# A change to a kernel

A Trainium2 kernel in raw Bass. Each change is traced through the code before it is run; then its result is given, and at the end why.

## The inputs

From the reference program:

~~~python
D_MODEL = 1024
BATCH = 1
SEQ = 256
DEPTH = 2
HEAD_DIM = 64
ROT_DIM = HEAD_DIM // 4
ROPE_THETA = 500000.0
NORM_EPS = 1e-6
Q_BLOCK = 128
D_FF = 2816
NEG_INF = -1e30
A_GROUPS = 4
A_CHUNK = 128
A_WIDTH = A_GROUPS * HEAD_DIM
B_HEADS = 12
B_KV_HEADS = 3
B_WIDTH = B_HEADS * HEAD_DIM
B_KV_WIDTH = B_KV_HEADS * HEAD_DIM
CMP_LEN = 32
CMP_STRIDE = 16
CMP_HIDDEN = 256
SLC_BLOCK = 64
SLC_TOPN = 8
WINDOW = 512
N_BRANCH = 3
FORCE_SCORE = 1e4
C_HEADS = 8
C_WIDTH = C_HEADS * HEAD_DIM
IDX_HEADS = 4
IDX_DIM = 32
IDX_ROT = IDX_DIM // 4
DSA_TOPK = 256
D_HEADS = 8
D_WIDTH = D_HEADS * HEAD_DIM
MOBA_BLOCK = 256
MOBA_TOPK = 3
EVEN_SPLITS = (2 * A_WIDTH, B_WIDTH) + (B_KV_WIDTH,) * 6 + (B_HEADS * N_BRANCH,)
ODD_SPLITS = (C_WIDTH, HEAD_DIM, HEAD_DIM, IDX_HEADS * IDX_DIM, IDX_DIM, IDX_HEADS, D_WIDTH, D_WIDTH, D_WIDTH)
EVEN_IN = sum(EVEN_SPLITS)
ODD_IN = sum(ODD_SPLITS)
MIX_OUT = A_WIDTH + B_WIDTH
N_EVEN = (DEPTH + 1) // 2
N_ODD = DEPTH // 2
DEPTH_2 = 1
def setup_inputs(seed=0):
    out = dict(first_inputs(seed))
    for name, value in second_inputs(seed + 1).items():
        if name != "x":
            out[name + "_2"] = value
    return out
def setup_inputs(seed=0):
    import zlib
    import numpy as np
    out = dict(_drawn_inputs(seed))
    spreads = {}
    factors = {'ev_cmp_pos_k': 4.312,
     'g_mix_2': 3.409,
     'w1_2': 3.445,
     'w2_2': 3.109,
     'a0_2': 3.999,
     'k_k_2': 62.1,
     'k_a_2': 2.902,
     'lnx_g_2': 58.16,
     'lnx_b_2': 40.218,
     'b_rgate_2': 34.49,
     'b_igate_2': 18.587,
     'g_ffn_2': 2.749,
     'b_rg_2': 6.04,
     'b_re_2': 27.786,
     'g_final_2': 28.014,
     'conv_b_2': 7.695,
     'b_ada_f_2': 3.105}
    for name, (base, spread) in spreads.items():
        noise = np.random.default_rng([zlib.crc32(name.encode()), seed]).standard_normal(out[name].shape)
        drawn = base * np.exp(spread * noise) if base else spread * noise
        out[name] = jnp.asarray(drawn.astype(out[name].dtype))
    for name, factor in factors.items():
        out[name] = (out[name] * factor).astype(out[name].dtype)
    return out
~~~

## The kernel

This version passes the check below. Parts that the changes do not touch are left out, as marked.

~~~python
from contextlib import ExitStack
import numpy as np
import concourse.bass as bass
from concourse import mybir
ALU = mybir.AluOpType
ACT = mybir.ActivationFunctionType
F32 = mybir.dt.float32
F32R = mybir.dt.float32r
I32 = mybir.dt.int32
U32 = mybir.dt.uint32
AX = mybir.AxisListType
P = 128
T = 256
# ... lines 14 to 56 left out
    ("sgu_wT", 512), ("sgu_n", 256), ("w2k", 128), ("w2v", 128), ("pos_k", 16), ("pos_v", 16),
    ("lw1", 512), ("la1", 512), ("lg1", 1024), ("lw2", 512), ("la2", 512), ("lg2", 512),
    ("wr", 512), ("wi", 512), ("wre", 288), ("bre", 36),
]
# ... lines 61 to 67 stand in the diff
        out[n] = (at, w)
        at += w
    return out, at
COFF, NCOL = offsets(COLS)
KOFF, NCON = offsets(CONSTS)
def const_array():
    a = np.zeros((P, NCON), np.float32)
    def put(n, v):
        o, w = KOFF[n]
        a[:v.shape[0], o:o + w] = v.reshape(v.shape[0], w)
    i = np.arange(P)
    put("ident", np.eye(P))
    put("ones", np.ones((P, P)))
    put("bones", (i[:, None] // 64 == i[None, :] // 64) * 1.0)
    put("triT", (i[:, None] <= i[None, :]) * 1.0)
    tri = np.where(i[None, :] <= i[:, None], 0.0, NEG)
    put("madd0", tri)
    put("madd1", np.concatenate([np.zeros((P, P)), tri], 1))
    t = i[:, None, None] + 128 * np.arange(2)[None, :, None]
    ok = (np.arange(15)[None, None, :] * 16 + 31) <= t
    put("cm01", ok * 1.0)
    put("cmadd", np.where(ok, 0.0, NEG))
    inv = np.float32(500000.0) ** (-np.arange(0, 16, 2, dtype=np.float32) / np.float32(16))
# ... lines 91 to 101 stand in the diff
        self.eng, self.seen, self.count, self.last = eng, {}, {}, None
    def wait_ge(self, sem, value):
        if self.seen.get(id(sem), 0) < value:
            self.seen[id(sem)] = value
            self.eng.wait_ge(sem, value)
    def up(self, sem):
        self.count[id(sem)] = self.count.get(id(sem), 0) + 1
        self.last = (sem, self.count[id(sem)])
        return sem, 1
# ... lines 111 to 120 left out
    place, before, user, cyc = [], [], {}, 0
# ... lines 122 to 131 left out
def build(nc, W, S, K, XI, POS, OUT):
    with ExitStack() as ctx:
# ... lines 134 to 140 left out
        at = {order[i]: n for n, i in enumerate(split_slots)}
# ... lines 142 to 182 left out
        ps = ctx.enter_context(nc.psum_tensor("ps", [P, 8, 512], F32))
        d_pos, d_x, d_cons, d_cols, d_mats, d_out = signals("d_pos d_x d_cons d_cols d_mats d_out")
        d_ring = signals("d_ring0 d_ring1 d_ring2 d_ring3")
        (v_own,) = signals("v_own")
# ... lines 187 to 201 left out
        p_pp, p_tm, v_tm, a_tm, v_pb, p_gm, v_gm4, v_tt = signals("p_pp p_tm v_tm a_tm v_pb p_gm v_gm4 v_tt")
        p_n1, a_n1, p_n2, v_n2, a_av, a_wt, p_sa, v_sa, a_sa, v_un = signals("p_n1 a_n1 p_n2 v_n2 a_av a_wt p_sa v_sa a_sa v_un")
        a_gm, p_un, v_ya, v_mg, a_mh, v_ml = signals("a_gm p_un v_ya v_mg a_mh v_ml")
        v_yc, a_ys, v_yv, a_yr, v_yn, p_yt = signals("v_yc a_ys v_yv a_yr v_yn p_yt")
        v_wk, a_wk, p_wk = signals("v_wk a_wk p_wk")
# ... lines 207 to 217 left out
        def KC(n, a=None, b=None):
            o, w = KOFF[n]
            a, b = (0, w) if a is None else (a, b)
            return cons[:, o + a:o + b]
        ident = KC("ident")
# ... lines 223 to 233 left out
            def get(n):
                for sg_ in segs:
                    if sg_[1] - sg_[0] >= n:
                        sg_[0] += n
                        return AR[:, sg_[0] - n:sg_[0]]
                raise AssertionError((n, segs))
# ... lines 240 to 268 left out
        def lo(n):
            return WL[:, split_place[n], :]
        def act_split(act, q, *ns):
            for n in ns:
                i = split_slots[n]
                for c in range(4):
# ... lines 275 to 278 left out
                    act.activation(hi(n)[:, c * 512:c * 512 + 512], ring[:, i % RING, c * 512:c * 512 + 512], ACT.Copy).then_inc(*q.up(a_wh))
        def dve_split(v, q, *ns):
            for n in ns:
                i = split_slots[n]
                for c in range(4):
                    s = slice(c * 512, c * 512 + 512)
                    q.wait_ge(a_wh, 4 * n + c + 1)
                    ins = v.tensor_tensor(lo(n)[:, s], ring[:, i % RING, s], hi(n)[:, s].bitcast(F32), ALU.subtract)
                    if c == 3:
                        ins.then_inc(*q.up(v_wl))
        def mm3(pe, out, ah, al, bh, bl, start, stop, skip=False):
            pe.matmul(out, ah, bh, start=start, stop=False, skip_group_check=skip)
            pe.matmul(out, ah, bl, start=False, stop=False, skip_group_check=skip)
            return pe.matmul(out, al, bh, start=False, stop=stop, skip_group_check=skip)
# ... lines 293 to 297 left out
        def pe_row(pe, q, n, bank):
            for th in range(2):
                m = pe.matmul(ps[:, bank, th * 128:th * 128 + 128], KC("ones"), DG[:, n + th, :], start=True, stop=True)
            m.then_inc(*q.up(p_row))
        def dve_diag(v, q, n, r):
            v.tensor_tensor(DG[:, n:n + 2, :], ident.unsqueeze(1).broadcast_to([P, 2, 128]), r.unsqueeze(2).broadcast_to([P, 2, 128]), ALU.mult).then_inc(*q.up(v_sq))
# ... lines 304 to 315 left out
        def act_two_norms(act, q, x, shift):
# ... lines 317 to 323 left out
            for i in range(4):
                for k in (2 * i, 2 * i + 1):
                    ins = act.activation(TMP[:, k, :], XT[:, k, :], ACT.Copy, scale=g12[:, k:k + 1])
# ... lines 327 to 330 left out
            for i in range(4):
# ... lines 332 to 336 left out
                act.activation(HH[:, 2 * i:2 * i + 2, :], SQ[:, 2 * i:2 * i + 2, :], ACT.Copy).then_inc(*q.up(a_hh))
        def dve_two_gains(v, q, gain):
            v.memset(on2[:, :, 0:1], 1.0).then_inc(*q.up(v_sq))
            v.tensor_tensor(g12, gain, C("nf"), ALU.mult).then_inc(*q.up(v_own))
            v.tensor_tensor(on2[:, :, 1:2], C("nf").unsqueeze(2), C("nf").unsqueeze(2), ALU.mult).then_inc(*q.up(v_sq))
        def dve_two_norms(v, q):
# ... lines 343 to 355 left out
            for i in range(5):
                if i < 4:
                    q.wait_ge(a_sq, 28 + i + 1)
                    q.wait_ge(p_row, 1)
                    v.tensor_tensor(SQ[:, 2 * i:2 * i + 2, :], TMP[:, 2 * i:2 * i + 2, :], ps[:, 5, 0:T].unsqueeze(1).broadcast_to([P, 2, T]), ALU.mult).then_inc(*q.up(v_xn))
# ... lines 361 to 367 left out
        def pe_last_norm(pe, q):
            q.wait_ge(v_oa, PASSES)
            for k in range(8):
                q.wait_ge(a_sq, 36 + k // 2 + 1)
                for th in range(2):
                    m = pe.matmul(ps[:, 6 + th, 0:1], SQ[:, k, th * 128:(th + 1) * 128], KC("ones", 0, 1), start=k == 0, stop=k == 7)
# ... lines 374 to 376 left out
        def act_last_norm(act, q, x, gain, shift):
# ... lines 378 to 383 left out
            for i in range(4):
                for k in (2 * i, 2 * i + 1):
                    ins = act.activation(SQ[:, k, :], XT[:, k, :], ACT.Copy, scale=gain[:, k:k + 1])
# ... lines 387 to 392 left out
        def dve_last_norm(v, q):
# ... lines 394 to 397 left out
            for i in range(4):
# ... lines 399 to 401 left out
                v.tensor_tensor(x, x, ps[:, 5, 0:T].unsqueeze(1).broadcast_to([P, 2, T]), ALU.mult).then_inc(*q.up(v_xn))
# ... lines 403 to 407 left out
        def pe_late_norm(pe, q, tag, columns=False):
# ... lines 409 to 416 left out
        def act_late_norm(act, q, tag, x, gain, before=(), between=(), columns=False):
# ... lines 418 to 443 left out
        def dve_late_norm(v, q, tag, before=(), between=(), columns=False):
# ... lines 445 to 518 left out
        def act_units(act, q, tag, extra=None):
            n, h0, d0 = 11, half0(tag), down0(tag)
            for i in range(2 * n):
# ... lines 522 to 528 left out
                act.activation(AH[:, si, :], AF[:, si, 0, :], ACT.Copy).then_inc(*q.up(a_ah))
# ... lines 530 to 532 left out
        def dve_units(v, q, tag, extra=None):
            n, h0, d0 = 11, half0(tag), down0(tag)
            for i in range(2 * n):
# ... lines 536 to 540 left out
                v.tensor_tensor(AF[:, si], ps[:, b, :].rearrange("p (a t) -> p a t", a=2), RS[:, :].unsqueeze(1).broadcast_to([P, 2, T]), ALU.mult).then_inc(*q.up(v_gu))
# ... lines 542 to 678 left out
        def act_proj_tile(act, q, tag, t, Z):
# ... lines 680 to 684 left out
            act.activation(Z[:, 1, 512 * g:512 * g + w], ps[:, banks[t], 0:w], ACT.Copy, scale=RC[:, 1:2]).then_inc(*q.up(a_z))
# ... lines 686 to 723 left out
        def copy_heads(eng, q, dst, n, g0, banks, parity, rows=128):
            for i in range(0, n, 4):
# ... lines 726 to 733 left out
                else:
                    eng.activation(o, s, ACT.Copy).then_inc(*q.up(a_hT))
# ... lines 736 to 758 left out
        def act_masks(act, q):
            act.activation(mkI, ident, ACT.Copy).then_inc(*q.up(a_mk))
            act.activation(mkC, KC("madd0"), ACT.Copy).then_inc(*q.up(a_mk))
# ... lines 762 to 815 left out
        def act_turn(act, q, items, i, i0, ch0, PT):
# ... lines 817 to 819 left out
            act.activation(PT[:, i % 2, 0:512], ps[:, 4, :], ACT.Copy).then_inc(*q.up(a_pt))
# ... lines 821 to 849 left out
        def pe_attention(pe, q, items, i0, s0, PT, free, side=iter(())):
# ... lines 851 to 889 left out
        def act_proj_out(act, q, s):
            for n in range(4):
                oh, ol, x = o_parts(n)
                q.wait_ge(p_ot, 4 * s + n + 1)
                act.activation(oh, x, ACT.Copy).then_inc(*q.up(a_oh))
# ... lines 895 to 899 left out
        def pe_proj_res(pe, q, tag, b0, done, bank, behind=None):
# ... lines 901 to 927 left out
        get = carve((4096, RB))
        eZ = get(2 * 2468).rearrange("p (a n) -> p a n", a=2)
        kct = [AR[:, o:o + T] for o in [RB + 18432 + i * T for i in range(5)] + [RB + 9728]]
        get = carve((RB, RB + 4096))
# ... lines 932 to 934 left out
        get = carve((RB + 9984, RB + 14336), (RB + 18432, NAR - 640))
# ... lines 936 to 939 left out
        get = carve((0, 4096), (RB + 4096, RB + 8192), (RB + 14336, RB + 18432))
# ... lines 941 to 1016 left out
        def act_even_side(act, q):
# ... lines 1018 to 1024 left out
            for a in range(2):
                q.wait_ge(p_ct, a + 1)
                act.activation(pct[:, a], ps[:, 7, 0:384].rearrange("p (g t) -> p g t", g=3), ACT.Copy).then_inc(*q.up(a_ct))
# ... lines 1028 to 1030 left out
        def dve_even_side(v, q):
# ... lines 1032 to 1057 left out
            def before(a):
                pv = pc[:, a, :, 0:15]
                q.wait_ge(p_cs, a + 1)
                v.scalar_tensor_tensor(out=pv, in0=ps[:, (7, 5)[a], 0:180].rearrange("p (h n) -> p h n", h=12), scalar=0.125,
                                       in1=KC("cmadd", 15 * a, 15 * a + 15).unsqueeze(1).broadcast_to([P, 12, 15]), op0=ALU.mult, op1=ALU.add).then_inc(*q.up(v_own))
# ... lines 1063 to 1065 left out
                v.tensor_tensor(pv, pv, cst[:, 0, a, :].unsqueeze(2).broadcast_to([P, 12, 15]), ALU.subtract).then_inc(*q.up(v_cm))
            def behind(a):
# ... lines 1068 to 1075 left out
                v.tensor_tensor(pv, pv, KC("cm01", 15 * a, 15 * a + 15).unsqueeze(1).broadcast_to([P, 12, 15]), ALU.mult).then_inc(*q.up(v_cp))
# ... lines 1077 to 1084 left out
            for a in range(2):
                for n, (h0, h1) in enumerate(((0, 8), (8, 12))):
                    q.wait_ge(p_co, 2 * a + n + 1)
                    q.own()
                    v.tensor_tensor(ctmp[:, 0:h1 - h0, :], ps[:, 7, 0:64 * (h1 - h0)].rearrange("p (h d) -> p h d", d=64),
                                    cst[:, 1, a, h0:h1].unsqueeze(2).broadcast_to([P, h1 - h0, 64]), ALU.mult).then_inc(*q.up(v_co))
# ... lines 1091 to 1135 left out
        def act_kct(act, q, i):
# ... lines 1137 to 1139 left out
            act.activation(kct[i][0:64, :], ps[0:64, KT_BANKS[i], 0:T], ACT.Copy).then_inc(*q.up(a_kt))
# ... lines 1141 to 1160 left out
        def dve_even_early(v, q):
# ... lines 1162 to 1174 left out
            for w, pn in enumerate(("pos_k", "pos_v")):
                for h in range(3):
# ... lines 1177 to 1179 left out
                    pv = C(pn).unsqueeze(2)
# ... lines 1181 to 1196 left out
        def pe_even(pe, q):
# ... lines 1198 to 1209 left out
            def free(q, i):
# ... lines 1211 to 1214 left out
            pe_attention(pe, q, even_items, 0, 0, ePT, free, pe_even_side(pe, q))
# ... lines 1216 to 1223 left out
        def dve_even(v, q):
# ... lines 1225 to 1231 left out
            v.tensor_tensor(sw, sw, KC("triT").unsqueeze(1).broadcast_to([P, 4, 128]), ALU.mult).then_inc(*q.up(v_ev))
# ... lines 1233 to 1236 left out
            def finish(v, q, item, o, r):
# ... lines 1238 to 1241 left out
                if br == 0:
                    v.tensor_tensor(z, o, r.unsqueeze(2).broadcast_to([P, 4, 64]), ALU.mult).then_inc(*q.up(v_o))
                else:
                    v.tensor_tensor(otmp, o, r.unsqueeze(2).broadcast_to([P, 4, 64]), ALU.mult).then_inc(*q.up(v_o))
# ... lines 1246 to 1254 left out
        def pool_even(pool, q):
            z_done(q, 0, 3)
            for a in range(2):
                for w in range(2):
                    src = eZ[:, a, 1152 + 192 * w:1152 + 192 * (w + 1)].rearrange("p (h d) -> p h d", h=3)
                    pool.tensor_copy(kv2[:, a, w], src.unsqueeze(2).broadcast_to([P, 3, 2, 64])).then_inc(*q.up(g_kv))
            q.wait_ge(p_kt, 6)
            q.wait_ge(v_ev, 1)
            for a in range(2):
                for w in range(2):
                    src = eZ[:, a, 768 + 192 * w:768 + 192 * (w + 1)].rearrange("p (h d) -> p h d", h=3)
                    pool.tensor_copy(kv2[:, a, w], src.unsqueeze(2).broadcast_to([P, 3, 2, 64])).then_inc(*q.up(g_kv))
# ... lines 1267 to 1270 left out
        get = carve((4096, RB))
        oZ = get(2 * 2340).rearrange("p (a n) -> p a n", a=2)
        get = carve((RB, RB + 4096), (RB + 8192, RB + 14336))
        oQD, oKD, oQC = [get(8 * 128).rearrange("p (n t) -> p n t", n=8) for _ in range(3)]
        oKC = get(2 * 128).rearrange("p (n t) -> p n t", n=2)
        get = carve((0, 4096), (RB + 4096, RB + 8192), (RB + 14336, RB + 18432))
# ... lines 1277 to 1293 left out
        def half64(h):
            return slice(64 * (h % 2), 64 * (h % 2) + 64)
# ... lines 1296 to 1308 left out
        def pe_odd_early(pe, q):
# ... lines 1310 to 1316 left out
            for th in range(2):
                nk = 128 * (th + 1)
                for h in range(4):
                    r = slice(32 * (h % 2), 32 * (h % 2) + 32)
# ... lines 1321 to 1338 left out
        def pe_odd(pe, q):
            q.wait_ge(v_z, 9)
            pe_proj_tile(pe, q, "odin", 8)
            def free(q, i):
# ... lines 1343 to 1354 left out
            pe_attention(pe, q, odd_items, ITEMS0, SECONDS0, oPT, free, pe_odd_side(pe, q))
# ... lines 1356 to 1371 left out
        def topk(v, q):
            for th in range(2):
# ... lines 1374 to 1384 left out
                v.tensor_tensor(ms, w_, KC("madd%d" % th), ALU.add).then_inc(*q.up(v_ix))
                yield
        def dve_odd_early(v, q, chosen_first):
# ... lines 1388 to 1396 left out
            for th in range(2):
# ... lines 1398 to 1410 left out
                v.tensor_tensor(w_, w_, KC("madd%d" % th), ALU.add).then_inc(*q.up(v_own))
# ... lines 1412 to 1429 left out
        def dve_odd(v, q, chosen_rest):
            dve_proj_tile(v, q, "odin", 8, oZ)
            def finish(v, q, item, o, r):
                br, th, heads = item[0], item[1], item[2]
                h0 = heads[0] + 8 * br
                v.tensor_tensor(Oh[:, th, h0:h0 + 4, :], o, r.unsqueeze(2).broadcast_to([P, 4, 64]), ALU.mult).then_inc(*q.up(v_o))
            dve_attention(v, q, odd_items, ITEMS0, CHUNKS0, oPT, finish, dve_odd_side(v, q, chosen_rest))
        get = carve((4096, RB + 4096))
        RKV = get(12 * T).rearrange("p (c t) -> p c t", c=12)
        XG = get(8 * T + 12)
        XB = XG[:, 0:4 * (T + 3)].rearrange("p (c t) -> p c t", c=4)
        GB = XG[:, 4 * (T + 3):8 * T + 12].rearrange("p (c t) -> p c t", c=4)
# ... lines 1442 to 1451 stand in the diff
        AI = get(4 * T).rearrange("p (c t) -> p c t", c=4)
        GG = get(4 * T).rearrange("p (c t) -> p c t", c=4)
        lr = get(T)
# ... lines 1455 to 1460 left out
        GM = get(16 * 512).rearrange("p (i n) -> p i n", i=16)
# ... lines 1462 to 1465 left out
        KKn = AR[:, 2048:3072].rearrange("p (c t) -> p c t", c=4)
        PPe, mid, emid = small[:, 472:476], small[:, 476:484].rearrange("p (c j) -> p c j", j=2), small[:, 484:488]
        TM = {nm: x.rearrange("p c t -> p (c t)").rearrange("p (j c t) -> p j c t", j=2, c=4)
# ... lines 1469 to 1480 stand in the diff
        pv45 = ps[:, 4:6, :].rearrange("p b (c t) -> p (b c) t", c=2)
        LORAS = (("lw1", "lw2", 64, LW, xm), ("la1", "la2", 64, AI, xk), ("lg1", "lg2", 128, GG, xm))
        def half_bank(b0, c):
            return ps[:, b0 + c // 2, (c % 2) * T:(c % 2) * T + T]
        def bank4(b):
            return ps[:, b, :].rearrange("p (w t) -> p w t", w=4)
        def mi(h, j):
            return 8 * (h // 4) + 4 * (h % 2) + 2 * (h // 2 % 2) + j
        def TT(i):
# ... lines 1490 to 1495 stand in the diff
                q.wait_ge(v_wl, n + 1)
                if g < 4:
                    q.wait_ge(v_x, 20 + b + 1)
# ... lines 1499 to 1502 left out
                for j in range(2):
                    for k in range(8):
                        c = slice(k * 256 + j * 128, k * 256 + j * 128 + 128)
                        q.wait_ge(v_hl, 4 * SPLIT_NORM["mix2"] + k // 2 + 1)
                        m = mm3(pe, ps[:, b, j * T:(j + 1) * T], hi(n)[:, c], lo(n)[:, c], HH[:, k, :], HL[:, k, :], k == 0, k == 7)
# ... lines 1508 to 1572 left out
        def pe_heads_sum(pe, q, src):
            for c in range(4):
                m = pe.matmul(half_bank(4, c), KC("bones"), src[:, c, :], start=True, stop=True)
            m.then_inc(*q.up(p_wk))
        def pe_second(pe, q):
# ... lines 1578 to 1605 left out
            q.wait_ge(v_pb, 4)
            for c2, way in ((0, 0), (0, 1), (2, 0), (2, 1)):
                for c in (c2, c2 + 1):
                    for j in range(2):
# ... lines 1610 to 1616 stand in the diff
                q.wait_ge(a_gm, 4)
                if n == 4:
                    q.wait_ge(v_tm, 1)
                for c in range(4):
                    m = pe.transpose(ps[:, 4 + n % 4, c * 128:(c + 1) * 128], x[:, c, :], ident)
                m.then_inc(*q.up(p_tm))
            q.wait_ge(v_n2, 4)
            for c in range(4):
                for j in range(2):
                    for r in range(2):
# ... lines 1627 to 1629 left out
                        pe.matmul(ps[:, b, 0:128], AI[r0:r0 + 64, c, 128 * j:128 * j + 128], rr[:, 128:256], start=True, stop=True, skip_group_check=True)
                        pe.matmul(ps[:, b, 128:384], Kr[r0:r0 + 64, c, 128 * j:128 * j + 128], rr, start=True, stop=True, skip_group_check=True).then_inc(*q.up(p_gm))
# ... lines 1632 to 1637 left out
            q.wait_ge(a_gm, 20)
            for n in range(1, 7):
                for s in range(4):
                    q.wait_ge(v_n2, 4 * n - 4 + s + 1)
# ... lines 1642 to 1649 stand in the diff
                    q.wait_ge(v_gm4, 4)
                    for h in range(8):
                        for j in range(2):
                            i = mi(h, j)
                            m = pe.matmul(ps[:, 4 + 2 * (i // 8), (i % 8) * 64:(i % 8) * 64 + 64], GM[:, i, 256:384], TM["v"][:, j, h // 2, 64 * (h % 2):64 * (h % 2) + 64],
                                          start=True, stop=True)
                    m.then_inc(*q.up(p_wk))
                for s in range(4):
                    e = 4 * n - 4 + s
# ... lines 1659 to 1674 stand in the diff
                r0, c = 64 * (h % 2), h // 2
                pe.matmul(ps[r0:r0 + 64, 6, c * 64:c * 64 + 64], TM["k"][:, 0, c, r0:r0 + 64], TM["v"][:, 0, c, r0:r0 + 64], start=h < 2, stop=False, skip_group_check=True)
            def out(h, j):
                return ps[:, 5 + 2 * (h % 2), (h // 2) * 64:(h // 2) * 64 + 64] if j else ps[:, 4, h * 64:h * 64 + 64]
            def v_out(j):
                for h in range(8):
                    pe.matmul(out(h, j), GM[:, mi(h, j), 384:512], TM["v"][:, j, h // 2, 64 * (h % 2):64 * (h % 2) + 64],
                              start=h < 1 + j, stop=False, skip_group_check=True)
            def sa_out(j):
                for h in range(8):
# ... lines 1685 to 1692 stand in the diff
            for h in range(8):
                pe.matmul(ps[:, 1 + h % 2, (h // 2) * 64:(h // 2) * 64 + 64], TT(mi(h, 1)), AV[:, mi(h, 1), :], start=h < 2, stop=False, skip_group_check=True)
            q.wait_ge(v_sa, 1)
            for h in range(8):
                r0, c = 64 * (h % 2), h // 2
                m = pe.matmul(ps[r0:r0 + 64, 6, c * 64:c * 64 + 64], TM["b"][:, 0, c, r0:r0 + 64], SA[:, 0, h, :], start=False, stop=True, skip_group_check=True)
            m.then_inc(*q.up(p_un))
            for h in range(8):
                r0, c = 64 * (h % 2), h // 2
                m = pe.matmul(ps[r0:r0 + 64, 3, c * 128:c * 128 + 128], TM["a"][:, 1, c, r0:r0 + 64], TT(mi(h, 1)), start=True, stop=True, skip_group_check=True)
# ... lines 1703 to 1706 left out
            for h in range(8):
                r0, c = 64 * (h % 2), h // 2
                m = pe.matmul(ps[:, 1 + h % 2, c * 64:c * 64 + 64], WT[r0:r0 + 64, c, :], UT[r0:r0 + 64, c, :], start=False, stop=True, skip_group_check=True)
            m.then_inc(*q.up(p_sa))
            v_out(1)
            for h in range(8):
                r0, c = 64 * (h % 2), h // 2
                pe.matmul(out(h, 1), GXt[r0:r0 + 64, c, 1, 1, :], UT[r0:r0 + 64, c, :], start=False, stop=False, skip_group_check=True)
            q.wait_ge(a_sa, 1)
            sa_out(1)
            for j in range(2):
                q.wait_ge(v_yn, j + 1)
                for c in range(4):
                    m = pe.transpose(ps[:, 3 * j, c * 128:(c + 1) * 128], YC[:, j, c * 128:(c + 1) * 128], ident)
# ... lines 1721 to 1723 left out
        def act_second(act, q):
# ... lines 1725 to 1728 left out
            for n, (w1, w2, r, dst, mix) in enumerate(LORAS):
# ... lines 1730 to 1732 left out
                act.activation(lr[0:r, :], ps[0:r, 4, 0:T], (ACT.Tanh, ACT.Copy, ACT.Sigmoid)[n]).then_inc(*q.up(a_l1))
                q.wait_ge(p_l2, n + 1)
                for c in range(4):
                    if n < 2:
                        act.activation(dst[:, c, :], half_bank(5, c), ACT.Sigmoid, bias=C(("w0", "a0")[n], c, c + 1)).then_inc(*q.up(a_l2))
                    else:
                        act.activation(dst[:, c, :], half_bank(5, c), ACT.Copy).then_inc(*q.up(a_l2))
                if n == 0:
                    q.wait_ge(v_wk, 1)
                    act.activation(GR, GR, ACT.Tanh).then_inc(*q.up(a_wk))
            q.wait_ge(v_wk, 2)
            act.activation(A_, A_, ACT.Sqrt).then_inc(*q.up(a_wk))
            act.activation(GR, GR, ACT.Sqrt).then_inc(*q.up(a_wk))
            q.wait_ge(v_wk, 5)
            act.activation(d4, d4, ACT.Sqrt).then_inc(*q.up(a_wk))
            q.wait_ge(v_wk, 7)
            act.activation(emid, mid[:, :, 1], ACT.Exp)
            act.activation(LW, LW, ACT.Exp).then_inc(*q.up(a_wk))
            act.activation(PP, CU, ACT.Exp).then_inc(*q.up(a_wk))
# ... lines 1752 to 1759 stand in the diff
            for n in range(16):
                c, j, r = n // 4, n // 2 % 2, n % 2
                q.wait_ge(p_gm, 4 + n + 1)
                act.activation(GM[:, mi(2 * c + r, j), 128:512], ps[:, 2 * r + j, 0:384], ACT.Copy).then_inc(*q.up(a_gm))
# ... lines 1764 to 1770 stand in the diff
            act.activation(warm, epsc, ACT.Sqrt)
            q.wait_ge(p_wk, 4)
            act.activation(WT, bank4(3), ACT.Copy).then_inc(*q.up(a_wt))
            q.wait_ge(p_sa, 2)
            act.activation(SA[:, 1].rearrange("p (c r) v -> p c r v", r=2), ps[:, 1:3, 0:256].rearrange("p r (c v) -> p c r v", c=4), ACT.Copy).then_inc(*q.up(a_sa))
            for j in range(2):
                q.wait_ge(v_yc, j + 1)
                act.activation(YS[:, j, :], YC[:, j, :], ACT.Square).then_inc(*q.up(a_ys))
                q.wait_ge(v_yv, j + 1)
                act.activation(gst[:, 1, j, :], gst[:, 1, j, :], ACT.Sqrt).then_inc(*q.up(a_yr))
            for n in range(4):
                q.wait_ge(v_mg, n + 1)
                act.activation(OH[:, 2 * n:2 * n + 2, :], MG[:, 2 * n:2 * n + 2, :], ACT.Copy).then_inc(*q.up(a_mh))
        def dve_second(v, q):
# ... lines 1785 to 1801 left out
            q.wait_ge(a_wk, 1)
# ... lines 1803 to 1819 left out
            q.wait_ge(a_wk, 3)
# ... lines 1821 to 1840 left out
            q.wait_ge(a_wk, 4)
# ... lines 1842 to 1847 left out
            for c in range(4):
                ins = v.tensor_tensor_scan(CU[:, c, :], KC("seg"), LW[:, c, :], 0.0, ALU.mult, ALU.add)
# ... lines 1850 to 1854 left out
            for c in range(4):
                ins = v.tensor_tensor(CUj[:, c], CUj[:, c], mid[:, c, :].unsqueeze(2).broadcast_to([P, 2, 128]), ALU.subtract)
# ... lines 1857 to 1864 left out
            q.wait_ge(a_wk, 7)
# ... lines 1866 to 1870 left out
            ins.then_inc(*q.up(v_own))
            v.tensor_tensor(AI, KKn, AI, ALU.mult).then_inc(*q.up(v_own))
            q.own()
            v.tensor_tensor(AI, AI, CU, ALU.mult).then_inc(*q.up(v_own))
# ... lines 1875 to 1902 stand in the diff
                                      zcol.unsqueeze(2).broadcast_to([P, 4, 384])).then_inc(*q.up(v_gm4))
                if n == 2:
                    q.wait_ge(a_l2, 12)
# ... lines 1906 to 1913 left out
            v.tensor_tensor(UT, ps[:, 6, 0:256].rearrange("p (c v) -> p c v", c=4), PPe.unsqueeze(2).broadcast_to([P, 4, 64]), ALU.mult).then_inc(*q.up(v_un))
# ... lines 1915 to 1920 left out
            def spread(k, j):
                return per_head(k, j).unsqueeze(3).broadcast_to([P, 4, 2, 64])
            def norm_mean(j):
# ... lines 1924 to 1928 left out
                v.tensor_tensor(heads(YC[:, j, :]), y_out(j), spread(0, j), ALU.add).then_inc(*q.up(v_yc))
            def norm_var(j):
                q.wait_ge(a_ys, j + 1)
                v.tensor_reduce(gst[:, 1, j, :], YS[:, j, :].rearrange("p (h v) -> p h v", h=8), AX.X, ALU.add).then_inc(*q.up(v_own))
# ... lines 1933 to 1937 left out
                v.tensor_tensor(heads(YC[:, j, :]), heads(YC[:, j, :]), spread(1, j), ALU.mult).then_inc(*q.up(v_yn))
            def norm_out(j):
                t = slice(128 * j, 128 * j + 128)
                q.own()
                q.wait_ge(p_yt, j + 1)
                v.tensor_tensor(Y[:, :, t], bank4(3 * j), GG[:, :, t], ALU.mult).then_inc(*q.up(v_own))
# ... lines 1944 to 1951 left out
            for n in range(4):
                c = slice(2 * n, 2 * n + 2)
# ... lines 1954 to 1959 left out
        get = carve((8192, RB))
# ... lines 1961 to 2014 left out
        def dve_shift(v, q):
            v.tensor_tensor(wsh, C("wre").rearrange("p (k n) -> p k n", k=8), shift2.unsqueeze(2).broadcast_to([P, 8, 36]), ALU.mult).then_inc(*q.up(v_lc))
        def pe_shift(pe, q):
            q.wait_ge(v_lc, 1)
            q.wait_ge(v_ml, 4)
            for k in range(8):
                m = pe.matmul(ps[:, 7, 64:100], KC("ones"), wsh[:, k, :], start=k == 0, stop=k == 7)
# ... lines 2022 to 2025 left out
        def pe_pair(pe, q, p):
# ... lines 2027 to 2035 left out
            for th in range(2):
                for kk in range(2):
                    o = kk * T + th * 128
                    m = pe.matmul(ps[:, 6 + th, 0:1], SX[:, o:o + 128], KC("ones", 0, 1), start=2 * p + kk == 0, stop=2 * p + kk == 7)
            if p == 3:
                m.then_inc(*q.up(p_ss))
            for th in range(2):
                for kk in range(2):
                    w = 2 * th + kk
                    m = pe.transpose(ps[:, p, w * 128:(w + 1) * 128], SQ[:, 2 * p + kk, th * 128:(th + 1) * 128], ident)
            m.then_inc(*q.up(p_xt))
        def act_pair(act, q, p):
            q.wait_ge(*xr("wout2")(p))
            for k in (2 * p, 2 * p + 1):
                ins = act.activation(SQ[:, k, :], XT[:, k, :], ACT.Copy, scale=gm[:, 8 + k:9 + k])
# ... lines 2051 to 2054 left out
        def pe_routing(pe, q):
            q.wait_ge(v_mr, 3)
            for a in range(2):
                m = pe.matmul(ps[0:32, 6, 0:1], sel2[:, a, :], KC("ones", 0, 1), start=a == 0, stop=a == 1)
            m.then_inc(*q.up(p_mr))
            q.wait_ge(a_mr, 1)
            tri, cb = KC("triT"), CB[0:32, :]
            for n, parts in enumerate((((tri, 0),), ((KC("ones"), 0), (tri, 1)), (), ())):
                o = 128 + 32 * n
                for i, (w, a) in enumerate(parts):
                    pe.matmul(ps[:, 6, o:o + 32], w, sel2[:, a, :], start=n == 0 and i == 0, stop=False, skip_group_check=True)
                if n < 3:
                    m = pe.matmul(ps[:, 6, o + 1:o + 32], cb, tri[0:32, 0:31], start=False, stop=True, skip_group_check=True)
                else:
                    m = pe.matmul(ps[:, 6, o:o + 32], cb, tri[0:32, 0:32], start=False, stop=True, skip_group_check=True)
# ... lines 2070 to 2085 left out
        def pe_slots(pe, q):
# ... lines 2087 to 2093 left out
            for j in range(4):
                for a in range(2):
                    m = pe.transpose(ps[:, 6 + j // 2, (j % 2) * 256 + a * 128:(j % 2) * 256 + a * 128 + 128], Gv[:, a, 128 * j:128 * j + 128].bitcast(F32), ident)
                if j % 2:
                    m.then_inc(*q.up(p_mr))
        def act_routing(act, q):
# ... lines 2100 to 2103 left out
            for n in range(4):
                g, th = divmod(n, 2)
                q.wait_ge(p_xt, 2 * g + 2)
                act.activation(XK[:, 0, th, g * 512:g * 512 + 512].rearrange("p (b n) -> p b n", b=2), ps[:, 2 * g:2 * g + 2, th * 256:th * 256 + 256], ACT.Copy,
                               scale=RC[:, th:th + 1]).then_inc(*q.up(a_xh))
            q.wait_ge(p_mr, 2)
            act.activation(CB[0:32, :], ps[0:32, 6, 0:1].broadcast_to([32, 128]), ACT.Copy).then_inc(*q.up(a_mr))
            q.wait_ge(v_mr, 2)
            act.activation(eg, eg, ACT.Exp).then_inc(*q.up(a_mr))
            for k in range(8):
                if k == 4:
                    q.wait_ge(v_mr, 8)
                    act.activation(ELf, ELf, ACT.Exp).then_inc(*q.up(a_mr))
                    act.activation(warm3, KC("ones", 0, 1), ACT.Silu)
# ... lines 2118 to 2120 left out
        def dve_routing(v, q):
            b4 = st8[:, 0, :].unsqueeze(2).broadcast_to([P, 2, 4])
# ... lines 2123 to 2144 left out
            v.tensor_tensor(EL_, le, gm1.unsqueeze(3).broadcast_to([P, 2, 4, 8]), ALU.add).then_inc(*q.up(v_own))
# ... lines 2146 to 2212 left out
            v.tensor_tensor(ELf, ELf, st8[:, 2, :].unsqueeze(2).broadcast_to([P, 2, 32]), ALU.mult).then_inc(*q.up(v_mr))
            sorted_low(7)
            dve_expert_split(v, q, 3)
        def dve_masks(v, q):
# ... lines 2217 to 2230 left out
            v.tensor_tensor(A2, blocks, first_.unsqueeze(1).broadcast_to([P, 4, 32]), ALU.is_equal).then_inc(*q.up(v_own))
# ... lines 2232 to 2236 left out
            v.tensor_tensor(S1, S1, experts.unsqueeze(1).broadcast_to([P, 3, 32]), ALU.mult).then_inc(*q.up(v_own))
# ... lines 2238 to 2255 left out
        def act_expert_split(act, q, n):
# ... lines 2257 to 2259 left out
            for c in range(2):
                s = slice(c * 1024, c * 1024 + 1024)
                act.activation(h[:, s], ring[:, i % RING, s], ACT.Copy).then_inc(*q.up(a_wh))
# ... lines 2263 to 2273 left out
        def pe_experts(pe, q):
# ... lines 2275 to 2316 left out
            for j in range(4):
                for c in range(8):
                    for h in range(2):
                        q.wait_ge((a_os, v_os)[h], j + 1)
                        m = pe.matmul(half_bank(0, c), XSk[:, j, h, c, :], Cv[:, j, :], start=j == 0 and h == 0 and c % 2 == 0, stop=j == 3 and h == 1,
                                      skip_group_check=True)
                    if j == 3 and c % 2:
                        m.then_inc(*q.up(p_res))
        def act_experts(act, q):
            for u in range(PASSES + 2):
# ... lines 2327 to 2334 left out
                if 0 <= i < PASSES:
# ... lines 2336 to 2338 left out
                    act.activation(acc[:, i % 2, :], ps[:, 2, (i % 2) * 256:(i % 2) * 256 + 256], ACT.Copy).then_inc(*q.up(a_ah))
                if u == 0:
                    for b in range(2):
                        q.wait_ge(p_mr, 6)
                        act.activation(GT[:, 512 * b:512 * b + 512], ps[:, 6 + b, :], ACT.Copy).then_inc(*q.up(a_mr))
                if u + 1 < N_EXP:
# ... lines 2345 to 2351 left out
                    act.activation(XW[:, w % 2, :], XS[:, bass.ds(j, 1), :, :].rearrange("p j h n -> p (j h n)"), ACT.Copy).then_inc(*q.up(a_xw))
                if u + 2 < PASSES:
                    act_expert_split(act, q, 2 * u + 4)
                if u >= PASSES - 2:
# ... lines 2356 to 2359 left out
                    act.activation(XS[:, j, 0, :], OA[:, j, :], ACT.Copy).then_inc(*q.up(a_os))
# ... lines 2361 to 2632 left out
def pack_cols(i):
    a = np.zeros((P, NCOL), np.float32)
    def put(n, v):
        o, w = COFF[n]
        a[:v.shape[0], o:o + w] = v.reshape(v.shape[0], w)
# ... lines 2638 to 2693 left out
~~~

## The check

Each version is built for the chip and then run in the instruction-level simulator with its race detector on. The run must end, and the outputs must be finite and agree with the reference within bounds. A version can fail by a data race, a semaphore race, a deadlock, NaN or inf, wrong values, a read of memory that it has not written, or a refusal by the build. The simulator fills memory that was never written with NaN and refuses most reads of bytes that still belong to an earlier tile.

## Change 1, to the kernel above

~~~diff
--- before.py
+++ after.py
@@ -61,7 +61,7 @@
 CONSTS = [
     ("ident", 128), ("ones", 128), ("bones", 128), ("triT", 128), ("madd0", 128), ("madd1", 256),
     ("cm01", 30), ("cmadd", 30), ("inv", 8), ("gnot", 384), ("seg", 256),
-] + [(f"lv{m}", 128) for m in range(7)] + [(f"lt{m}", 128) for m in range(7)]
+] + [(f"lv{m}", 64) for m in range(6)] + [(f"lt{m}", 64) for m in range(6)] + [("id64", 64), ("free", 960)]
 def offsets(spec):
     at, out = 0, {}
     for n, w in spec:
@@ -91,11 +91,12 @@
     put("inv", np.broadcast_to(inv[None, :], (P, 8)))
     put("gnot", np.stack([i[:, None] > i[None, :], i[:, None] >= i[None, :], i[:, None] > i[None, :]], 1) * 1.0)
     put("seg", np.broadcast_to((np.arange(256) % 128 != 0)[None, :] * 1.0, (P, 256)))
-    for n in range(7):
+    i, k = i[:, None] % 64, i[None, :64]
+    for n in range(6):
         m = 1 << n
-        lo = (i[:, None] // (2 * m) == i[None, :] // (2 * m)) & (i[:, None] // m % 2 == 1) & (i[None, :] // m % 2 == 0)
-        put(f"lv{n}", lo * 1.0)
-        put(f"lt{n}", lo.T * 1.0)
+        put(f"lv{n}", ((i // (2 * m) == k // (2 * m)) & (i // m % 2 == 1) & (k // m % 2 == 0)) * 1.0)
+        put(f"lt{n}", ((i // (2 * m) == k // (2 * m)) & (i // m % 2 == 0) & (k // m % 2 == 1)) * 1.0)
+    put("id64", (i == k) * 1.0)
     return a
 class Line:
     def __init__(self, eng):
@@ -1442,10 +1443,10 @@
         SG = get(16 * T).rearrange("p (c t) -> p c t", c=16)
         get = carve((0, 4096), (4096 + 36 * T + 12, NAR))
         MG = get(2048).rearrange("p (c t) -> p c t", c=8)
-        XX = get(2048).rearrange("p (i t) -> p i t", i=16)
+        XX = get(2048)
         DX = AR[:, NAR - 2048:NAR].rearrange("p (c t) -> p c t", c=8)
         xm = get(8 * T).rearrange("p (c t) -> p c t", c=8)
-        xk = XX.rearrange("p i t -> p (i t)").rearrange("p (k t) -> p k t", k=8)
+        xk = XX.rearrange("p (k t) -> p k t", k=8)
         GR, GI = MG[:, 0:4, :], MG[:, 4:8, :]
         XC = XB[:, :, 3:T + 3]
         LW = get(4 * T).rearrange("p (c t) -> p c t", c=4)
@@ -1469,12 +1470,13 @@
               for nm, x in zip("bkav", (LW, xm[:, 0:4, :], xm[:, 4:8, :], SQ[:, 0:4, :]))}
         SA = RKV[:, 4:8, :].rearrange("p c t -> p (c t)").rearrange("p (j h v) -> p j h v", j=2, h=8)
         UT = lr.rearrange("p (c v) -> p c v", c=4)
-        TN = XG[:, 0:2048].rearrange("p (i t) -> p i t", i=16)
+        TN, TD = XG[:, 0:1024].rearrange("p (i t) -> p i t", i=16), XG[:, 1024:2048].rearrange("p (i t) -> p i t", i=16)
+        XD = XX[:, 0:1024].rearrange("p (i t) -> p i t", i=16)
         TT2 = [x.rearrange("p c t -> p (c t)").rearrange("p (i t) -> p i t", i=8) for x in (Rr, d4)]
         AV = AI.rearrange("p c t -> p (c t)").rearrange("p (i v) -> p i v", i=16)
-        WT = XX[:, 0:4, :]
-        YC = XX[:, 8:16, :].rearrange("p i t -> p (i t)").rearrange("p (j n) -> p j n", j=2)
-        YS = TN[:, 0:8, :].rearrange("p i t -> p (i t)").rearrange("p (j n) -> p j n", j=2)
+        WT = XX[:, 0:512].rearrange("p (c t) -> p c t", c=4)
+        YC = XX[:, 1024:2048].rearrange("p (j n) -> p j n", j=2)
+        YS = XG[:, 0:1024].rearrange("p (j n) -> p j n", j=2)
         Y = Rr
         zcol = small[:, 502:503]
         gst = small[:, 128:160].rearrange("p (k j h) -> p k j h", k=2, j=2)
@@ -1490,6 +1492,11 @@
             return TT2[i // 8][:, i % 8, :]
         def TT4(s):
             return TT2[s // 2][:, 4 * (s % 2):4 * (s % 2) + 4, :]
+        HALVES = (slice(0, 64), slice(64, 128))
+        def masked(n, s):
+            return KC(n).bitcast(U32)[s].unsqueeze(1).broadcast_to([s.stop - s.start, 4, 64])
+        def four(b, n=0):
+            return ps[:, b, 256 * n:256 * n + 256].rearrange("p (w t) -> p w t", w=4)
         def pe_win2(pe, q):
             for g in range(18):
                 n, b = at[("win2", g)], g % 4
@@ -1610,7 +1617,11 @@
                         for r in range(2):
                             i, r0 = mi(2 * c + r, j), 64 * r
                             a, b = GXt[r0:r0 + 64, c, j, 0, :], AI[r0:r0 + 64, c, 128 * j:128 * j + 128]
-                            m = pe.matmul(ps[:, 4 * way + i // 4, (i % 4) * 128:(i % 4) * 128 + 128], (a, b)[way], (b, a)[way], start=True, stop=True, skip_group_check=True)
+                            if way:
+                                m = pe.matmul(ps[:, 4 + i // 4, (i % 4) * 128:(i % 4) * 128 + 128], b, a, start=True, stop=True, skip_group_check=True)
+                            else:
+                                for d in HALVES:
+                                    m = pe.matmul(ps[d, i // 8, (i % 8) * 64:(i % 8) * 64 + 64], a[:, d], b[:, d], start=True, stop=True, skip_group_check=True)
                 m.then_inc(*q.up(p_gm))
             def token_major(n):
                 x = (AI[:, :, 0:128], Kr[:, :, 0:128], GXt[:, :, 1, 0, :], Vr[:, :, 0:128], Vr[:, :, 128:256])[n]
@@ -1642,8 +1653,12 @@
                     if n > 1:
                         q.wait_ge(a_n1, 4 * n - 8 + s + 1)
                     for w in range(4):
-                        i = 4 * s + w
-                        m = pe.matmul(ps[:, s, w * 128:(w + 1) * 128], GM[:, i, 0:128], TN[:, i, :], start=True, stop=True)
+                        i, o = 4 * s + w, slice(w * 64, w * 64 + 64)
+                        if n < 6:
+                            for d in HALVES:
+                                m = pe.matmul(ps[d, s, o], GM[d, i, d], TN[d, i, :], start=True, stop=True, skip_group_check=True)
+                        else:
+                            m = pe.matmul(ps[64:128, s, o], GM[0:64, i, 64:128], TN[0:64, i, :], start=True, stop=True, skip_group_check=True)
                     m.then_inc(*q.up(p_n1))
                 if n == 6:
                     q.wait_ge(v_n2, 24)
@@ -1659,16 +1674,21 @@
                     b1, b2 = 4 + (2 * s) % 4, 5 + (2 * s) % 4
                     q.wait_ge(a_n1, e + 1)
                     if e >= 2:
-                        q.wait_ge(v_tt, e + 4)
+                        q.wait_ge(v_tt, e + 3)
                     for w in range(4):
-                        i = 4 * s + w
-                        m = pe.matmul(ps[:, b2, w * 128:(w + 1) * 128], XX[:, i, :], TT(i), start=True, stop=True)
+                        i, o = 4 * s + w, slice(w * 64, w * 64 + 64)
+                        if n < 6:
+                            for d in HALVES:
+                                m = pe.matmul(ps[d, b2, o], XD[d, i, :], TD[d, i, :], start=True, stop=True, skip_group_check=True)
+                        else:
+                            m = pe.matmul(ps[0:64, b2, o], XD[64:128, i, :], TD[64:128, i, :], start=True, stop=True, skip_group_check=True)
                     if n < 6:
                         if e >= 2:
                             q.wait_ge(v_n2, 4 + e - 1)
                         for w in range(4):
-                            i = 4 * s + w
-                            m = pe.matmul(ps[:, b1, w * 128:(w + 1) * 128], TT(i), XX[:, i, :], start=True, stop=True)
+                            i, o = 4 * s + w, slice(w * 64, w * 64 + 64)
+                            for d in HALVES:
+                                m = pe.matmul(ps[d, b1, o], TD[d, i, :], XD[d, i, :], start=True, stop=True, skip_group_check=True)
                     m.then_inc(*q.up(p_n2))
             q.wait_ge(a_av, 2)
             for h in range(8):
@@ -1685,8 +1705,8 @@
                     m = pe.matmul(out(h, j), GM[:, mi(h, j), 128:256], SA[:, j, h, :], start=False, stop=True, skip_group_check=True)
                 m.then_inc(*q.up(p_wk))
             v_out(0)
-            q.wait_ge(v_tt, 29)
-            q.wait_ge(a_n1, 24)
+            q.wait_ge(v_tt, 28)
+            q.wait_ge(a_n1, 28)
             for h in range(8):
                 m = pe.matmul(ps[:, 0, h * 64:h * 64 + 64], TT(mi(h, 0)), AV[:, mi(h, 0), :], start=True, stop=True)
             m.then_inc(*q.up(p_sa))
@@ -1752,8 +1772,7 @@
             q.own()
             act.activation(CU, CU, ACT.Exp, scale=-1.0).then_inc(*q.up(a_wk))
             q.wait_ge(p_raw, 6)
-            act.activation(TN, ident.unsqueeze(1).broadcast_to([P, 16, 128]), ACT.Copy).then_inc(*q.up(a_wk))
-            act.activation(TT2[1], ident.unsqueeze(1).broadcast_to([P, 8, 128]), ACT.Copy).then_inc(*q.up(a_wk))
+            act.activation(XG[:, 0:2048].rearrange("p (i t) -> p i t", i=32), KC("id64").unsqueeze(1).broadcast_to([P, 32, 64]), ACT.Copy).then_inc(*q.up(a_wk))
             for s in range(4):
                 q.wait_ge(p_gm, s // 2 * 2 + 2)
                 act.activation(GM[:, 4 * s:4 * s + 4, 0:128], bank4(4 + s), ACT.Copy).then_inc(*q.up(a_gm))
@@ -1764,7 +1783,12 @@
             for e in range(24):
                 s = e % 4
                 q.wait_ge(p_n1, e + 1)
-                act.activation(XX[:, 4 * s:4 * s + 4, :], bank4(s), ACT.Copy).then_inc(*q.up(a_n1))
+                d = HALVES[1] if e >= 20 else slice(0, 128)
+                act.activation(XD[d, 4 * s:4 * s + 4, :], four(s)[d], ACT.Copy).then_inc(*q.up(a_n1))
+            q.wait_ge(v_tt, 24)
+            for n in range(2):
+                for d in HALVES:
+                    act.activation(TT2[n][d, :, d], TD[d, 8 * n:8 * n + 8, :], ACT.Copy).then_inc(*q.up(a_n1))
             q.wait_ge(p_wk, 3)
             for b in range(2):
                 act.activation(AV[:, 8 * b:8 * b + 8, :], ps[:, 4 + 2 * b, :].rearrange("p (i v) -> p i v", i=8), ACT.Copy).then_inc(*q.up(a_av))
@@ -1875,28 +1899,32 @@
             v.tensor_tensor(Kr, Kr, CU, ALU.mult).then_inc(*q.up(v_own))
             v.tensor_tensor(PPe, PP[:, :, 127], emid, ALU.mult).then_inc(*q.up(v_wk))
             q.own()
-            v.tensor_copy(TT2[0], ident.unsqueeze(1).broadcast_to([P, 8, 128])).then_inc(*q.up(v_tt))
+            for n in range(2):
+                v.memset(TT2[n][64:128, :, 0:64], 0.0).then_inc(*q.up(v_own))
             v.memset(zcol, 0.0).then_inc(*q.up(v_own))
             q.own()
-            q.wait_ge(a_wk, 9)
+            q.wait_ge(a_wk, 8)
+            every = slice(0, 128)
             for s in range(4):
                 q.wait_ge(p_gm, s // 2 * 2 + 1)
-                v.copy_predicated(TN[:, 4 * s:4 * s + 4, :], KC("lv0").bitcast(U32).unsqueeze(1).broadcast_to([P, 4, 128]), bank4(s)).then_inc(*q.up(v_n2))
+                v.copy_predicated(TN[:, 4 * s:4 * s + 4, :], masked("lv0", every), four(s // 2, s % 2)).then_inc(*q.up(v_n2))
             for s in range(4):
                 q.wait_ge(a_gm, s + 1)
-                v.copy_predicated(TT4(s), KC("lt0").bitcast(U32).unsqueeze(1).broadcast_to([P, 4, 128]), GM[:, 4 * s:4 * s + 4, 0:128]).then_inc(*q.up(v_tt))
+                for d in HALVES:
+                    ins = v.copy_predicated(TD[d, 4 * s:4 * s + 4, :], masked("lt0", d), GM[d, 4 * s:4 * s + 4, d])
+                ins.then_inc(*q.up(v_tt))
             for n, x in enumerate((TM["b"][:, 0], TM["k"][:, 0], TM["a"][:, 1], TM["v"][:, 0], TM["v"][:, 1])):
                 q.wait_ge(p_tm, n + 1)
                 v.tensor_copy(x, bank4(4 + n % 4)).then_inc(*q.up(v_tm))
             for n in range(1, 7):
-                lv = KC(f"lv{n}").bitcast(U32).unsqueeze(1).broadcast_to([P, 4, 128])
-                lt = KC(f"lt{n}").bitcast(U32).unsqueeze(1).broadcast_to([P, 4, 128])
                 for s in range(4):
-                    i = slice(4 * s, 4 * s + 4)
+                    i, b1, b2 = slice(4 * s, 4 * s + 4), 4 + (2 * s) % 4, 5 + (2 * s) % 4
                     q.wait_ge(p_n2, 4 * n - 4 + s + 1)
-                    v.copy_predicated(TT4(s), lt, bank4(5 + (2 * s) % 4)).then_inc(*q.up(v_tt))
                     if n < 6:
-                        v.copy_predicated(TN[:, i, :], lv, bank4(4 + (2 * s) % 4)).then_inc(*q.up(v_n2))
+                        v.copy_predicated(TD[:, i, :], masked(f"lt{n}", every), four(b2)).then_inc(*q.up(v_tt))
+                        v.copy_predicated(TN[:, i, :], masked(f"lv{n}", every), four(b1)).then_inc(*q.up(v_n2))
+                    else:
+                        v.tensor_copy(TT4(s)[0:64, :, 64:128], four(b2)[0:64]).then_inc(*q.up(v_tt))
                 if n < 5:
                     q.wait_ge(a_gm, 20)
                     v.copy_predicated(GM[:, 4 * n - 4:4 * n, 128:512], KC("gnot").bitcast(U32).unsqueeze(1).broadcast_to([P, 4, 384]),
~~~

### Trace

1. The diff in order.
   - `CONSTS`: fourteen 128-wide masks become twelve 64-wide masks, `id64` and `free`.
   - `const_array`: masks built modulo 64.
   - Views: `XX` flat; `TN`, `TD` halves of `XG[:, 0:2048]`; `XD`, `WT`, `YC`, `YS` restated.
   - Helpers `HALVES`, `masked`, `four`.
   - `pe_second`: way 0 writes 64x64 blocks into banks 0 and 1; the level products become diagonal blocks; v_tt wait `e + 3`; final waits v_tt 28, a_n1 28.
   - `act_second`: one identity copy; `XD` copies; four `TT2` copies.
   - `dve_second`: `TT2` memsets, a_wk 8, `TD`/`TN` updates, and a level-6 copy.

2. Constants. The old width is 14 × 128 = 1792. The new one is 12 × 64 + 64 + 960 = 1792, so `NCON` stands. The right side of `i, k = i[:, None] % 64, i[None, :64]` uses the old `i`, giving (128,1) and (1,64). Each mask is (128,64), which `put` accepts. `lt` exchanges the odd and even conditions, so it is the transpose within a block.

3. Views. `XG` holds 8 × 256 + 12 = 2060 columns and 2048 are used. `WT` was four rows of 128, which is columns 0:512; it still is. `YC` is 1024:2048 as before, and `YS` is `XG[:, 0:1024]` as before. `XD` ends at 1024, clear of `YC`.

4. Who first writes `TN` and `TD`? One ACT copy of `id64` fills 32 blocks, hence both, after `q.wait_ge(p_raw, 6)`. The printed a_wk increments are tanh 1, sqrt 2 and 3, `d4` 4, `LW` 5, `PP` 6, `CU` 7, and this copy 8. DVE waits `a_wk, 8` before its predicated copies. Closed.

5. `TT2` coverage. DVE zeros `[64:128, :, 0:64]`; ACT copies both diagonal blocks; DVE fills `[0:64, :, 64:128]` at level 6. All four quarters of each 128x128 matrix are written. `Rr` and `d4` lose earlier contents to the memsets. The old ACT write of `d4` followed `p_raw` 6; the new memset precedes DVE's `a_wk, 8` wait. Which operands p_raw covers is in left-out lines, so no finding rests on it.

6. v_tt. There are 4 increments at level 0 (only the second half's copy signals, and DVE is strict FIFO), then 24, total 28. At e=2 the wait is 5: step e=0 of the loop signals 4+1=5, so bank 5 has been read. At e=12 the wait is 15, step 10's signal. At e=23 it is 26, step 21's signal, and both use bank 7. For e=0 and 1 the `TD` writes precede DVE's v_tm copies, and PE's fifth transpose waits `v_tm, 1`. The final 28 agrees.

7. a_n1. 24 loop increments plus four make 28. ACT waits `v_tt, 24` = 4 + 20, which is all `TD` updates through n=5. Could this hang? ACT has by then signalled 24, so PE can finish level 6 without the four later copies. PE's wait for 28 follows that. No cycle.

8. v_n2. 4 + 20 = 24. PE at n=6 waits 21 to 24, all signalled by n=5. At n=1 it waits 1 to 4. The b1 wait `4 + e - 1` is e+3, step e-2's increment. Closed.

9. Values. Way 0 makes N = aᵀb; GM holds bᵀa = Nᵀ. For n<6, `GM[d, i, d]`ᵀ · `TN` = N·T per block, then `XD`ᵀ·`TD` = (TNT)ᵀ, and `TD`ᵀ·`XD` = TNT. At n=6, `GM[0:64, i, 64:128]`ᵀ·`TN[0:64]` = N21·T11, held in partitions 64:128. Then `XD[64:128]`ᵀ·`TD[64:128]` is (T22·N21·T11)ᵀ, put in the upper right. Algebra closed.

10. Level-6 operands: `XD[d]` with d=64:128 for e≥20 reads `four(s)[64:128]`, the rows PE just wrote. The DVE copy reads `four(b2)[0:64]`, also written. ACT and DVE then write disjoint columns of `TT2[0:64]`: 0:64 against 64:128. No overlap.

11. Way 0's bank use. The old bank for way 0 was `i // 4`; the new is `ps[d, i // 8, ...]`. `mi(h, j)` contains `4 * (h % 2)`. For c=0, j=0: r=0 gives i=0, r=1 gives i=4. The old banks were 0 and 1. The new bank is 0 for both, at columns 0:64 and 256:320.
   The operands are `GXt[r0:r0 + 64, ...]` and `AI[r0:r0 + 64, ...]`, with r0 = 0 and then 64. The row tile is therefore 0 for r=0 and 64 for r=1. Issue order for c=0, j=0 is (row 0, out 0:64), (row 0, out 64:128), (row 64, out 0:64), (row 64, out 64:128), all in bank 0.

12. Does anything separate row tile 0 from row tile 64 there? No wait stands inside the c, j, r, d loops; `p_gm` is signalled only after the group. The Trainium skill's PSUM page says that two TensorE writes from different row tiles of one tiling mode into one bank × quadrant raise a collision, and that software must keep them apart. Its TensorE page says that matmuls on distinct row groups run concurrently, so queue order only makes them start and end in order. Disjoint columns do not help, since the collision is by bank and quadrant.

13. Is this new? In way 1, `4 + i // 4` still sends r=0 to bank 4 and r=1 to bank 5. The Gram products use `2 * r + j`, and the `WT` product uses `1 + h % 2`. These keep row tiles in separate banks. A middle trip, c=1, j=1, has i=3 and i=7: old banks 0 and 1, new bank 0. The last, c=3, j=1, has i=11 and i=15: old banks 2 and 3, new bank 1. Every trip mixes row tiles.

14. The level loop for n<6 also uses two row tiles in one bank, but rows 0:64 write quadrants 0 and 1 while rows 64:128 write quadrants 2 and 3. The skill's measured collisions need a shared quadrant, so this is the weaker case. For n=6 each product uses one row tile per bank.

15. Readers of banks 0 and 1. DVE at s=0,1 waits `p_gm` 1 and reads bank 0; at s=2,3 it waits 3 and reads bank 1. PE meanwhile writes 4, 5, then 1, then 6, 7. The Gram products wait `v_n2, 4`. No cross-engine conflict.

16. Weighing. Counts, values, space and cross-engine order close on the printed lines. The one open fault is step 11: row tiles 0 and 64 put concurrent products into one bank and the same quadrants, with nothing between them. Whether the simulator's detector models overlap within TensorE is not shown, so the forecast of a PSUM bank conflict in the first way-0 group carries real doubt.

Verdict before the run: it fails with a data race (chance of passing: 45 in 100).

### Result

The version failed with a data race.

~~~text
PsumBankConflict: PSUM bank conflict (core 0): PE WRITE(ps) and the earlier PE WRITE(ps) both use PSUM bank 0, partitions 0-31, and nothing orders them: the earlier instruction is PE instruction #8803 and engine PE is only synchronized with PE instructions through #8802. PSUM collision: two Tensor Engine matmuls from different row tiles (stationary operands at SBUF partitions 0 and 64, tiling mode 64x64) write the same PSUM bank quadrant (partitions 0-63 and 0-63) without ordering. The PE array runs different row tiles of one tiling mode concurrently; on trn2 this is NRT error 1004 (PSUM_COLLISION) at 4 or more fp32 columns per matmul and silently wrong sums at 1-2 columns.
Prior Instruction I-9531 :  PE Matmult wait:S[v_pb]>=4 out=[dt.float32@ps_set:[[4096, 64], [1, 64]]] in=[dt.float32@AR_set+16396:[[29984, 64], [1, 64]], dt.float32@AR_set+19724:[[29984, 64], [1, 64]]] start_tensor_calc=True stop_tensor_calc=True tile_size=(64, 64) tile_position=(0, 0) 
Current Instruction I-9533 :  PE Matmult out=[dt.float32@ps_set+256:[[4096, 64], [1, 64]]] in=[dt.float32@AR_set+1935372:[[29984, 64], [1, 64]], dt.float32@AR_set+1938700:[[29984, 64], [1, 64]]] start_tensor_calc=True stop_tensor_calc=True tile_size=(64, 64) tile_position=(64, 0) 
~~~

## Trying a fix

Steps 11 and 12 found it: #8803 follows #8802, with stationary operands at partitions 64 and 0, both in bank 0. A repair can give r=0 and r=1 separate banks; `i // 4` does so without waits, and the DVE read must follow it.

~~~diff
--- before.py
+++ after.py
@@ -1622,5 +1622,5 @@
                             else:
                                 for d in HALVES:
-                                    m = pe.matmul(ps[d, i // 8, (i % 8) * 64:(i % 8) * 64 + 64], a[:, d], b[:, d], start=True, stop=True, skip_group_check=True)
+                                    m = pe.matmul(ps[d, i // 4, (i % 4) * 64:(i % 4) * 64 + 64], a[:, d], b[:, d], start=True, stop=True, skip_group_check=True)
                 m.then_inc(*q.up(p_gm))
             def token_major(n):
@@ -1908,5 +1908,5 @@
             for s in range(4):
                 q.wait_ge(p_gm, s // 2 * 2 + 1)
-                v.copy_predicated(TN[:, 4 * s:4 * s + 4, :], masked("lv0", every), four(s // 2, s % 2)).then_inc(*q.up(v_n2))
+                v.copy_predicated(TN[:, 4 * s:4 * s + 4, :], masked("lv0", every), four(s)).then_inc(*q.up(v_n2))
             for s in range(4):
                 q.wait_ge(a_gm, s + 1)
~~~

Row tile 0 now writes banks 0 and 2, row tile 64 banks 1 and 3, the banks way 0 used before the change. `four(s)` reads the four blocks of bank s after the same `p_gm` counts, and no increment moves. Within a level the products mix row tiles only across different quadrants. The remaining risk is a fault hidden so far, chiefly the early `TT2[1]` memset, whose readers stand partly in left-out lines. Chance of passing: 77 in 100.

The patched version passed the check.

The run confirms that the separate banks and the matching read pass together; the patched version was not run on a chip. The patch cures the fault and adds no wait. It gives up only way 0's packing into banks 0 and 1.

The cause says "#8803 follows #8802". In the message #8803 is the earlier write of the colliding pair, its operand at partition 0, and #8802 is the point through which PE is synchronized.

## Why change 1 failed

The Trainium skill's PSUM page gives the deciding rule: different row tiles of one tiling mode may not write one bank and quadrant at the same time, and software must keep them apart.

Before the change `i // 4` protected these lines: it sent the heads of each c, j trip to two different banks.

A chip would be harmed (not run): with 64 columns per matmul, the PSUM page and the message both give error 1004.

The trace in hindsight. The forecast was right, by the real cause. Steps 11 and 12 decided it and hold; the message's pair is the first and third matmul of step 11's list.

Step 16's doubt, whether the detector models overlap within TensorE, is settled: it does. Step 5 left the early `TT2` memsets to lines not printed; the patched version keeps them, and the simulator raised nothing.

Step 14's weaker case, two row tiles in one bank but in different quadrants, also stays in the patched version and passes. That says nothing of a chip: the PSUM page's measured row-tile collisions share a quadrant, but it also quotes AWS that different row tiles cannot access the same bank at the same time.

To carry over. When outputs of half-height matmuls are packed more densely into PSUM, compute bank and quadrant for every pair of matmuls whose operands start at different row tiles and which nothing orders; disjoint columns of one bank do not keep them apart. Comparing only neighbours in the queue would have missed this fault: the second and third matmuls of step 11's list write different quadrants, while the first and third share theirs.
